# A change to a kernel

A Trainium2 kernel in Tile. Each change is traced through the code before it is run; then its result is given, and at the end why.

## The inputs

From the reference program:

~~~python
D_MODEL = 1024
BATCH = 1
SEQ = 256
DEPTH = 1
GRID_W = 64
CTX_LEN = 256
N_DIR = 2
CONV_K = 5
CHUNK = 64
EPS = 1e-6
FFN_RES = 0.5
D_FF = 2816
GDN_HEADS = 8
GDN_DK = 128
GDN_DV = 128
GDN_QK = GDN_HEADS * GDN_DK
GDN_V = GDN_HEADS * GDN_DV
MB_INNER = 2 * D_MODEL
MB_HEADDIM = 64
MB_HEADS = MB_INNER // MB_HEADDIM
MB_GROUPS = 2
MB_HPG = MB_HEADS // MB_GROUPS
MB_STATE = 128
MB_XBC = MB_INNER + 2 * MB_GROUPS * MB_STATE
IN_SIZES = (2 * GDN_QK + GDN_V, GDN_V, N_DIR * GDN_HEADS, N_DIR * GDN_HEADS, MB_INNER, MB_XBC, N_DIR * MB_HEADS, 2 * D_MODEL)
D_IN = 2 * GDN_QK + 2 * GDN_V + 2 * N_DIR * GDN_HEADS + MB_INNER + MB_XBC + N_DIR * MB_HEADS + 2 * D_MODEL
kernel_name = "hybrid_gdn_ssd_macaron_prefix"
_first_inputs = setup_inputs
_narrow_inputs = setup_inputs
~~~

The reference program's inputs, by name, type and shape:

~~~text
x: float32 [1, 256, 1024]
c: float32 [1, 1024]
ctx: float32 [1, 256, 1024]
c_ctx: float32 [1024]
w_ada: float32 [1, 1024, 9216]
b_ada: float32 [1, 9216]
norm_g: float32 [1, 3, 1024]
ffn_w_gu: float32 [1, 2, 1024, 5632]
ffn_w_down: float32 [1, 2, 2816, 1024]
w_in: float32 [1, 1024, 10848]
gdn_conv_w: float32 [1, 5, 3072]
gdn_A_log: float32 [1, 2, 8]
gdn_dt_bias: float32 [1, 2, 8]
gdn_norm_g: float32 [1, 128]
mb_conv_w: float32 [1, 5, 2560]
mb_conv_b: float32 [1, 2560]
mb_A_log: float32 [1, 2, 32]
mb_dt_bias: float32 [1, 2, 32]
mb_D: float32 [1, 32]
mb_norm_g: float32 [1, 2048]
w_branch_gdn: float32 [1, 1024, 1024]
w_branch_mb: float32 [1, 2048, 1024]
w_out: float32 [1, 1024, 1024]
final_g: float32 [1024]
~~~

## The kernel

This version passes the check below. Parts that the changes do not touch are left out, as marked.

~~~python
from contextlib import ExitStack
import concourse.bass as bass
import concourse.tile as tile
from concourse import mybir
F32 = mybir.dt.float32
F32R = mybir.dt.float32r
AF = mybir.ActivationFunctionType
ALU = mybir.AluOpType
AX = mybir.AxisListType
PSUM = bass.MemoryType.PSUM
DRAM = bass.MemoryType.DRAM
P = 128
D = 1024
KD = 8
NL = 256
NT = 512
FF = 2816
MF = 22
EPS = 1e-6
TF = (2, 3, 0, 1)
TB = (3, 2, 1, 0)
S4 = 16
BANKS = dict(mm=2, tr=1, ch=2, sd=1, mg=2)
NRAW, NHI, NLO = 4, 3, 3
TAGS = dict(tA=4, tS=3, tL=2, tM=2, tZ=2)
T4 = 2
NCV = 2
POOLC = lambda t, s: False
PLAN = """10/k3 block_decay k6 5/elim 18/g5 13/dts 20/v2 g10 v7 13/m0 14/m1 13/chain_start s0 s1 m2 m3 22/q9
    B_part 27/x17 25/lat_h 22/C_part 30/zB5 g17 zA9 chain_out 13/s2 s3 14/gdn_norm 15/ssd_pre h40 51/y0 gdn_out y1 70/mb_out"""
NG = 5
GQ = 0
SSE = "gvg"
EST = ("t4", "tt")
OFA = 0
WPR = 3
OSQ, YAL = "c4", "gggg"
F2A = ("ch", "sd")
F2T, W2L, HUT = ["mm", "mm", "mg", "mg", "tr", "ch"], "dve", "tZ"
CBT, S0T, XCT = "n8", "ring", "kt"
WAT = [("tt", "tt"), ("tt", "tt"), ("c4", "c4"), ("ring", "ring"), ("s4", "s4"), ("s4", "s4"), ("tt", "tt"), ("c4", "c4")]
DGA, DGB, DGM = "g", "av", "v"
PYD = ("sd", "tr")
XDT = "c4"
YOT = 'tA'
XWT = 'tS'
SSX = "vvvv"
SSY = "vv"
ZK = ()
ZV = 9
L2T = ('ch', 'tr')
GRT = ('c4', 'tt')
BG = (3, 0, 3)
WLO = ("dve", "dve")
TC_KW = dict(schedule_with_timeline_sim=True)
CHUNKS = ((8, 8, 6), (6, 6, 6, 4))
PASSES = (((0, 8), (8, 8), (16, 2), (18, 4)), ((0, 6), (6, 6), (12, 6), (18, 4)))
SQE = "gvgv"
NF = 3
LDA = 4
VL = XL = QL = ("dve",)
BL = ("dve",)
WOK = 0
WO0 = 0
MB4 = False
PSS = ("ch",)
PYO = ("mg", "ch")
L2A = (4,)
L2R = 2
WSP = ()
SQS = ("aaaa", "gaga")
KLO = ("dve", "dve")
KSP = 4
NB = (1, 3, 5, 7)
KCV = ("tt", 4)
PGT = ("sd",)
L2B = ("tr",)
KL = ("dve",)
MDE = 'vg'
BDE = "vg"
ADA_PE = [(0, 1), (2, 0)]
ADA_G = [(k, 1) for k in range(8)]
def body(tc, I, out, dbg=None):
    nc = tc.nc
    with ExitStack() as ctx:
        Kernel(tc, ctx, I, out, dbg).run()
class Ks:
    def __init__(self, kern, nk, n, name, dt=F32R, lazy=False, tag="s4"):
        w = min(nk, 1024 // n)
        self.new = lambda: (kern.s4 if tag == "s4" else kern.tt)([P, w, n], name, dt)
        self.t = [None if lazy else self.new() for _ in range(-(-nk // w))]
        self.w = w
    def __getitem__(self, k):
        if self.t[k // self.w] is None:
            self.t[k // self.w] = self.new()
        return self.t[k // self.w][:, k % self.w]
class Packed:
    def __init__(self, t):
        self.t = t
    def __getitem__(self, k):
        j = k // 2
        return self.t[j // 2 * 2][:, k % 2, NL * (j % 2):NL * (j % 2) + NL]
class Ring:
    def __init__(self, kern, nslots, name, tag="s4"):
        if tag == "s4":
            t = [kern.s4([P, 2, 512], f"{name}{i}") for i in range(nslots)]
        else:
            t = [kern.tp.tile([P, 2, 512], F32, tag=tag, bufs=nslots, name=f"{name}{i}") for i in range(nslots)]
        self.b = [x[:, j] for x in t for j in range(2)]
        self.i = 0
    def __call__(self, shape=None):
        a = self.b[self.i % len(self.b)]
        self.i += 1
        if shape is None:
            return a
        if len(shape) == 2:
            return a[:, 0:shape[1]]
        return a[:, 0:shape[1] * shape[2]].rearrange("p (a b) -> p a b", a=shape[1])
class Kernel:
    def __init__(self, tc, ctx, I, out, dbg):
        self.tc, self.nc, self.I, self.out = tc, tc.nc, I, out
        self.dbg = dbg or (lambda name, ap: None)
        pool = lambda name, bufs=1, **kw: ctx.enter_context(tc.tile_pool(name=name, bufs=bufs, **kw))
        self.cp = pool("const")
        self.wp = pool("wts")
        self.sp = pool("data")
        self.tp = pool("tmp")
        self.pm = pool("psm", space=PSUM)
        self.ps = pool("pss", space=PSUM)
        self.dp = pool("scr", space=DRAM)
        self.wprio = 2000000
        self.na = 0
        self.nst = 0
    def const(self, shape, name, dt=F32):
        return self.cp.tile(shape, dt, name=name)
    def load_const(self, name, shape, bcast=False):
        t = self.const(shape, name)
        src = self.I[name]
        self.nc.sync.dma_start(t, src.to_broadcast(shape) if bcast else src)
        return t
    def s4(self, shape, name, dt=F32):
        return self.sp.tile(shape, dt, tag="s4", bufs=S4, name=name)
    def prio(self, p):
        self.tc.cur_priority = 1000000 * p
    def t4(self, shape, name, dt=F32, bufs=3):
        return self.tp.tile(shape, dt, tag="t4", bufs=T4, name=name)
    def t2(self, shape, name, dt=F32, tag="tA"):
        return self.tp.tile(shape, dt, tag=tag, bufs=TAGS[tag], name=name)
    def mmp(self, shape=(P, 512), name="acc"):
        return self.pm.tile(list(shape), F32, tag="mm", bufs=BANKS["mm"], name=name)
    def mm4(self, i, shape=(P, 512), name="acc"):
        return self.mmp(shape, name) if i % 4 < 2 else self.smp(shape, name, "mg")
    def smp(self, shape=(P, 512), name="psx", tag="tr"):
        return self.ps.tile(list(shape), F32, tag=tag, bufs=BANKS[tag], name=name)
    def unit(self, src, eng="dve", ahead=True, slots=None):
        nc = self.nc
        n = src.shape[-1]
        keep, self.tc.cur_priority = self.tc.cur_priority, self.wprio if ahead else self.tc.cur_priority
        raw = self.raw([P, n], "raw")
        (nc.gpsimd if eng == "pool" and GQ else nc.sync).dma_start(raw, src)
        if slots:
            hi, lo = slots([P, n], "whk", F32R), slots([P, n], "wlk", F32R)
        else:
            hi = self.wp.tile([P, n], F32R, tag="whi", bufs=NHI, name="whi")
            lo = self.wp.tile([P, n], F32R, tag="wlo", bufs=NLO, name="wlo")
        nc.scalar.copy(hi, raw)
        w = n // (2 if eng in WSP or eng == "both" else 1)
        engs = dict(pool=[nc.gpsimd], dve=[nc.vector], both=[nc.gpsimd, nc.vector])[eng]
        for i, c in enumerate(range(0, n, w)):
            engs[i % len(engs)].tensor_tensor(lo[:, c:c + w], raw[:, c:c + w], hi[:, c:c + w].bitcast(F32), op=ALU.subtract)
        if ahead:
            self.wprio = self.tc.cur_priority
            self.tc.cur_priority = keep
        return hi, lo
    def raw(self, shape, name):
        return self.wp.tile(shape, F32, tag="raw", bufs=NRAW, name=name)
    def mm3(self, acc, wh, wl, xh, xl, start, stop):
        mm = self.nc.tensor.matmul
        mm(acc, wh, xh, start=start, stop=False)
        mm(acc, wh, xl, start=False, stop=False)
        mm(acc, wl, xh, start=False, stop=stop)
    def run(self):
        self.prio(1)
        self.setup()
        h = self.norm_h(0, NT, self.ada_first())
        self.ffn(0, h, NT, self.ada_rest())
        self.hF = self.const([P, KD, NL], "hF")
        self.mixer(self.norm_h(1, NT))
        self.ffn(1, None, NL, None)
        self.final()
    def setup(self):
        nc, I = self.nc, self.I
        cr = [self.t4([1, D], "crow") for _ in range(2)]
        for i in range(2):
            nc.scalar.dma_start(cr[i], I["crow"][:, i])
        spk = self.const([P, 112], "spk")
        nc.scalar.dma_start(spk, I["spk"])
        cT = spk[:, 0:16].rearrange("p (k s) -> p k s", s=2)
        self.norm_g = spk[:, 16:40].rearrange("p (i k) -> p i k", k=KD)
        self.b_ada = spk[:, 40:112]
        self.x = [Ks(self, KD, NL, "xl", F32), Ks(self, KD, NL, "xc", F32)]
        for i, n in enumerate(("xl", "xc")):
            for j in range(2):
                nc.sync.dma_start(self.x[i].t[j], I[n][:, 4 * j:4 * j + 4])
        ones = self.ones = self.const([P, P], "ones")
        nc.vector.memset(ones, 1.0)
        self.mhalf = self.const([P, 1], "mhalf")
        nc.vector.memset(self.mhalf, -0.5)
        self.cTs = self.const([P, KD, 2], "cTs")
        nc.scalar.activation(self.cTs, cT, AF.Silu)
        self.cs = [self.kt([P, D], "cs") for _ in range(2)]
        for i in range(2):
            for j in range(2):
                pc = self.mm4(2 * i + j)
                nc.tensor.matmul(pc, ones[0:1], cr[i][:, 512 * j:512 * j + 512], start=True, stop=True)
                nc.scalar.activation(self.cs[i][:, 512 * j:512 * j + 512], pc, AF.Silu)
        self.junk = self.t4([P, D], "junk")
        def tri(name, op, sign):
            t = self.const([P, P], name)
            nc.gpsimd.affine_select(out=t, in_=ones, pattern=[[-sign, P]], base=0, channel_multiplier=sign,
                                    compare_op=op, fill=0.0)
            return t
        self.ident = tri("ident", ALU.is_equal, 1)
        self.UT = tri("UT", ALU.is_ge, -1)
        self.LT = tri("LT", ALU.is_ge, 1)
        self.ada = [self.const([P, 72], "ada_l"), self.const([P, 40], "ada_c")]
    def ada_col(self, w, s, out, pool=False):
        if pool:
            pr = self.t4([P, D], "adap")
            self.nc.gpsimd.tensor_tensor(pr, w, self.cs[s], op=ALU.mult)
            self.nc.scalar.activation(pr, pr, AF.Copy, accum_out=out)
            return
        self.nc.vector.tensor_tensor_reduce(
            out=self.junk, in0=w, in1=self.cs[s], scale=1.0, scalar=0.0,
            op0=ALU.mult, op1=ALU.add, accum_out=out)
    def ada_first(self):
        nc, V = self.nc, self.nc.vector
        ad = self.const([P, KD, 2, 2], "ada0")
        sc = self.const([P, KD, 2], "sc0")
        pa = self.smp([P, KD, 2, 2], "pada", "ch")
        loads = []
        base = self.tc.cur_priority
        def load():
            k = len(loads)
            if k < KD:
                loads.append([self.tp.tile([P, 2, 512], F32, tag="ring", bufs=3, name="wada").rearrange("p a b -> p (a b)")
                              if t == "ring" else getattr(self, t)([P, D], "wada") for t in WAT[k]])
                keep, self.tc.cur_priority = self.tc.cur_priority, base + 100000 * k
                for c in range(2):
                    nc.sync.dma_start(loads[k][c], self.I["wada01"][k, c])
                self.tc.cur_priority = keep
        for k in range(LDA):
            load()
        for k in range(KD):
            w = loads[k]
            self.tc.cur_priority = base + 100000 * k + 100
            for c in range(2):
                if (k, c) in ADA_PE:
                    for q in range(KD):
                        nc.tensor.matmul(pa[:, k, c], w[c][:, q * P:q * P + P], self.cTs[:, q], start=q == 0, stop=q == KD - 1)
            for c in range(2):
                a = ad[:, k, c]
                b = self.b_ada[:, 8 * c + k:8 * c + k + 1].to_broadcast([P, 2])
                if (k, c) in ADA_PE:
                    V.tensor_tensor(a, pa[:, k, c], b, op=ALU.add)
                    continue
                self.ada_col(w[c], 0, a[:, 0:1])
                if (k, c) in ADA_G:
                    self.ada_col(w[c], 1, a[:, 1:2], True)
                else:
                    self.ada_col(w[c], 1, a[:, 1:2])
                V.tensor_tensor(a, a, b, op=ALU.add)
            V.scalar_tensor_tensor(out=sc[:, k], in0=ad[:, k, 1], scalar=1.0,
                                   in1=self.norm_g[:, 0, k:k + 1].to_broadcast([P, 2]), op0=ALU.add, op1=ALU.mult)
            load()
            self.tc.cur_priority = base + 100000 * k + 1000
            yield sc[:, k], ad[:, k, 0]
    def ada_rest(self):
        nc = self.nc
        def gen():
            for t in range(16, 72):
                w = self.raw([P, D], "wadat")
                nc.sync.dma_start(w, self.I["wadaT"][t - 16])
                for s in range(2 if t < 40 else 1):
                    self.ada_col(w, s, self.ada[s][:, t:t + 1], POOLC(t, s))
                if t in (23, 39, 47, 71):
                    lo = {23: 16, 39: 24, 47: 40, 71: 48}[t]
                    for s in range(2 if t < 40 else 1):
                        a = self.ada[s][:, lo:t + 1]
                        nc.vector.tensor_tensor(a, a, self.b_ada[:, lo:t + 1], op=ALU.add)
                yield
        return gen()
    def rsqrt(self, out, in_, scale, eps):
        self.nc.vector.tensor_scalar(out=out, in0=in_, scalar1=scale, scalar2=eps, op0=ALU.mult, op1=ALU.add)
        mh = self.mhalf
        if len(out.shape) == 3:
            mh = mh.rearrange("p (a o) -> p a o", o=1)
        self.nc.gpsimd.tensor_tensor(out, out, mh.to_broadcast(list(out.shape)), op=ALU.pow)
    def rstd_rows(self, streams, name, tag="sd"):
        nc = self.nc
        nt = 2 * len(streams)
        nst = self.nst
        ps = self.smp([P, nt], "pss", "sd")
        parts = []
        for i, s in enumerate(streams):
            a = self.t2([P, 2, NL], "sqa")
            b = self.t2([P, 2, NL], "sqb")
            if nt == 4:
                for j in range(4):
                    xj = self.x[s].t[j // 2][:, 2 * (j % 2):2 * (j % 2) + 2]
                    q = a if j == 0 else b
                    if SQS[i][j] == "a":
                        nc.scalar.activation(q, xj, AF.Square)
                    else:
                        nc.gpsimd.tensor_tensor(q, xj, xj, op=ALU.mult)
                    if j:
                        nc.vector.tensor_tensor(a, a, q, op=ALU.add)
                    if 0 < j < 3:
                        b = self.t2([P, 2, NL], "sqb", tag=("tM", "tZ", "tS", "tS")[2 * i + j - 1])
                nc.vector.tensor_tensor(a[:, 0], a[:, 0], a[:, 1], op=ALU.add)
                sums = (a[:, 0],)
            else:
                for k in range(KD):
                    q = a[:, 0] if k == 0 else b[:, k % 2]
                    nc.scalar.activation(q, self.x[s][k], AF.Square)
                    if 0 < k < KD - 1:
                        (nc.gpsimd if SQE[nst] == "g" else nc.vector).tensor_tensor(a[:, 0], a[:, 0], q, op=ALU.add)
                sums = (a[:, 0], q)
            self.nst += nt == 2
            nst = self.nst
            parts += [(q[:, t * P:t * P + P], 2 * i + t) for q in sums for t in range(2)]
        for i, (q, t) in enumerate(parts):
            nc.tensor.matmul(ps[:, t:t + 1], q, self.ones[:, 0:1], start=i == 0, stop=i == len(parts) - 1)
        r = self.const([P, nt], name)
        self.rsqrt(r, ps, 1.0 / D, EPS)
        pr = self.smp([P, nt * P], "psr", tag)
        for t in range(nt):
            nc.tensor.matmul(pr[:, t * P:t * P + P], r[:, t:t + 1].to_broadcast([P, P]), self.ident, start=True, stop=True)
        return pr
    def mod_cols(self, i, n):
        ns = n // NL
        sc = self.const([P, KD, ns], f"sc{i}")
        sh = self.const([P, KD, ns], f"sh{i}")
        self.sh2 = sh
        for s in range(ns):
            a = self.ada[s]
            self.nc.vector.scalar_tensor_tensor(out=sc[:, :, s], in0=a[:, 24 * i + 8:24 * i + 16], scalar=1.0,
                                                in1=self.norm_g[:, i], op0=ALU.add, op1=ALU.mult)
            self.nc.vector.tensor_copy(sh[:, :, s], a[:, 24 * i:24 * i + 8])
        for k in range(KD):
            yield sc[:, k], sh[:, k]
    def norm_h(self, i, n, mods=None):
        nc = self.nc
        hH = Ks(self, KD, n, f"hH{i}", F32R, True)
        hL = Ks(self, KD, n, f"hL{i}", F32R, True)
        if i == 1:
            groups = [((s,), self.rstd_rows((s,), f"rstd{i}{s}", "ch")) for s in (1, 0)]
        else:
            ss = (0, 1) if n == NT else (0,)
            groups = [(ss, self.rstd_rows(ss, f"rstd{i}"))]
        if i == 2:
            rrow = self.t2([P, NL], "rrow", tag="tL")
            nc.scalar.copy(rrow, groups[0][1])
            yield rrow
            mods = self.mods2
        mods = list(self.mod_cols(i, n)) if mods is None else mods
        for ss, r in groups:
            g0 = NL * ss[0]
            g1 = g0 + NL * len(ss)
            for k, (sc, sh) in enumerate(mods):
                t = self.t2([P, g1 - g0], "ht")
                for s in ss:
                    a, b = NL * s, NL * s + NL
                    u = t[:, a - g0:b - g0]
                    nc.vector.scalar_tensor_tensor(out=u, in0=self.x[s][k], scalar=sc[:, s:s + 1],
                                                   in1=r[:, a - g0:b - g0], op0=ALU.mult, op1=ALU.mult)
                    nc.scalar.activation(hH[k][:, a:b], u, AF.Identity, bias=sh[:, s:s + 1])
                    if i == 1 and s == 0:
                        nc.scalar.activation(self.hF[:, k], u, AF.Identity, bias=sh[:, s:s + 1])
                    nc.vector.scalar_tensor_tensor(out=hL[k][:, a:b], in0=u, scalar=sh[:, s:s + 1],
                                                   in1=hH[k].bitcast(F32)[:, a:b], op0=ALU.add, op1=ALU.subtract)
                yield hH, hL, k, slice(g0, g1)
    def scaled_h(self):
        nc = self.nc
        mods = self.mods2 = list(self.mod_cols(2, NL))
        sh = self.sh2
        N1 = NL + 2
        H = [self.s4([P, 3, N1], f"xH{j}", F32R) for j in range(3)]
        L = [self.s4([P, 3, N1], f"xL{j}", F32R) for j in range(3)]
        for j in range(3):
            n = min(3, KD - 3 * j)
            src = sh[:, 3 * j:3 * j + n, 0:1].to_broadcast([P, n, 2])
            nc.scalar.copy(H[j][:, 0:n, NL:N1], src)
            nc.vector.tensor_tensor(L[j][:, 0:n, NL:N1], src, H[j].bitcast(F32)[:, 0:n, NL:N1], op=ALU.subtract)
        for k, (sc, _) in enumerate(mods):
            h, l = H[k // 3][:, k % 3], L[k // 3][:, k % 3]
            nc.scalar.activation(h[:, 0:NL], self.x[0][k], AF.Copy, scale=sc[:, 0:1])
            nc.vector.scalar_tensor_tensor(out=l[:, 0:NL], in0=self.x[0][k], scalar=sc[:, 0:1],
                                           in1=h.bitcast(F32)[:, 0:NL], op0=ALU.mult, op1=ALU.subtract)
            yield h, l, k
    def all_h(self, gen):
        for hH, hL, k, cols in gen:
            pass
        return hH, hL
    def normed(self, acc):
        u = self.t2([P, NL], "hu", tag=HUT)
        b = self.t2([P, 1], "hb", tag=HUT)
        self.nc.vector.tensor_tensor(u, acc[:, 0:NL], self.rrow, op=ALU.mult)
        self.nc.scalar.copy(b, acc[:, NL:NL + 1])
        return u, b
    def ffn(self, i, hg_, n, bg):
        nc, I = self.nc, self.I
        wgu, wdn = I[f"wgu{i}"], I[f"wdn{i}"]
        streams = [(0, 0, NL)] + ([(1, NL, NT)] if n == NT else [])
        gcol = 16 if i == 0 else 64
        hg = []
# ... lines 417 to 419 left out
        if nf:
            tags = ["mm", "mm", "mg", "mg", "tr", "ch"] if i == 0 else F2T
            w = n + 2 * i
            first = [self.mmp([P, w]) if t == "mm" else self.smp([P, w], "acc", t) for t in tags[:nf]]
# ... lines 424 to 441 left out
        spare = list(F2A)
        for ch in CHUNKS[i]:
            aH, aL = Ks(self, ch, n, "aH"), Ks(self, ch, n, "aL", tag="tt")
            for m in range(ch):
                if first:
                    acc, first = first[0:2], first[2:]
# ... lines 448 to 474 left out
            if m0 == 0:
                for s, a, b in streams:
                    g = self.const([P, KD], f"hg{i}{s}")
                    nc.vector.tensor_scalar(out=g, in0=self.ada[s][:, gcol:gcol + 8], scalar1=0.5, scalar2=None,
                                            op0=ALU.mult)
                    hg.append(g)
            for k0, nk in ((k0, nk) for k0, nk in PASSES[i] if m0 <= k0 < m0 + ch):
                units = {}
                for grp in ([(1,), (0,)] if i == 0 and k0 + nk == MF else [tuple(range(len(streams)))]):
                    g0, g1 = NL * grp[0], NL * grp[-1] + NL
                    for t in range(8 * nk):
# ... lines 486 to 498 left out
                        if k == nk - 1:
                            for s in grp:
                                xs = self.x[s][m]
                                nc.vector.scalar_tensor_tensor(out=xs, in0=acc[:, NL * s - g0:NL * s - g0 + NL], scalar=hg[s][:, m:m + 1],
                                                               in1=xs, op0=ALU.mult, op1=ALU.add)
            m0 += ch
        if bg is not None:
            for _ in bg:
                pass
    def final(self):
        nc = self.nc
        fg = self.fg
        r = self.rstd_rows((0,), "rstdf")
        for k in range(KD):
            nc.scalar.activation(self.x[0][k], self.x[0][k], AF.Copy, scale=fg[:, k:k + 1])
        for j in range(4):
            y = self.t2([P, 2, NL], "y")
            nc.vector.tensor_tensor(y, self.x[0].t[j // 2][:, 2 * (j % 2):2 * (j % 2) + 2],
                                    r.rearrange("p (o n) -> p o n", o=1).to_broadcast([P, 2, NL]), op=ALU.mult)
            (nc.sync, nc.scalar)[j % 2].dma_start(self.out[:, 2 * j:2 * j + 2], y)
    def proj(self, name, u, hH, hL, n, lo="dve"):
        wh, wl = self.unit(self.I[name][u], lo)
        acc = self.mmp([P, n])
        for k in range(KD):
            sl = slice(k * P, k * P + P)
            self.mm3(acc, wh[:, sl], wl[:, sl], hH[k][:, 0:n], hL[k][:, 0:n], k == 0, k == KD - 1)
        return acc
    def whole(self, src):
        keep, self.tc.cur_priority = self.tc.cur_priority, self.wprio
        raw = self.raw([P, src.shape[-1]], "raw")
        self.nc.sync.dma_start(raw, src)
        self.wprio = self.tc.cur_priority
        self.tc.cur_priority = keep
        return raw
    def projf(self, name, u):
        w = self.whole(self.I[name][u])
        acc = self.mmp([P, NL])
        for k in range(KD):
            self.nc.tensor.matmul(acc, w[:, k * P:k * P + P], self.hF[:, k], start=k == 0, stop=k == KD - 1)
        return acc
    def conv_silu(self, acc, n, cw, outt=None, bias=None, cv=None):
        nc = self.nc
        R = n // 64
        cv = cv or self.cv
        buf = self.cbuf[self.ncb % len(self.cbuf)]
        self.ncb += 1
        a3 = acc.rearrange("p (r c) -> p r c", c=64)
        nc.scalar.copy(buf[:, 0:R, 2:66], a3)
        if R == 8:
            nc.scalar.copy(buf[:, 5:8, 0:2], a3[:, 4:7, 62:64])
            nc.scalar.copy(buf[:, 4:7, 66:68], a3[:, 5:8, 0:2])
        u = cv([P, n])
        u3 = u.rearrange("p (r c) -> p r c", c=64)
# ... lines 552 to 560 left out
    def mixer(self, hg):
        nc, I = self.nc, self.I
        wu = [self.abd_unit()] + [self.unit(I["wk"][h], KLO[h], slots=(self.c4, self.t4)[h]) for h in range(2)]
        accs = [self.mmp([96, NT]), self.mmp(), self.smp(name="acc", tag="mg")]
        late = []
        for hH, hL, k, cols in hg:
            for i, ((wh, wl), a) in enumerate(zip(wu, accs)):
# ... lines 568 to 572 left out
                else:
                    self.mm3(*arg)
        for _, _, arg in sorted(late, key=lambda x: x[:2]):
            self.mm3(*arg)
        self.hH, self.hL = hH, hL
        self.xsd = self.dp.tile([P, KD, NL], F32, name="xsd")
# ... lines 579 to 584 left out
        self.cv = Ring(self, NCV, "cv")
        take = lambda g, n=1: [next(g, None) for _ in range(n)]
        zB, zA, g, k = self.zB_gen(), self.zA_gen(), self.g_gen(), self.keys(accs[1:])
        G = dict(k=k, g=g, zB=zB, zA=zA, v=self.values(), x=self.xs_gen(), q=self.q_gen(), h=self.ssd_all())
        T = {}
# ... lines 590 to 609 left out
    def mix_setup(self):
        nc, V = self.nc, self.nc.vector
        self.ncb = self.ne = 0
        self.cbuf = [self.const([P, 8, 68], f"cbuf{i}") for i in range(2)]
        for b in self.cbuf:
            nc.gpsimd.memset(b, 0.0)
        cp = self.t2([P, 265], "cpk")
        nc.sync.dma_start(cp, self.I["cpk"])
        cc = self.const([P, 265], "cc")
        V.tensor_scalar(out=cc[:, 0:241], in0=cp[:, 0:241], scalar1=0.5, scalar2=None, op0=ALU.mult)
# ... lines 620 to 628 left out
        dt = lambda shape, name: self.dp.tile(shape, F32, name=name)
# ... lines 630 to 640 left out
    def abd_unit(self):
        nc = self.nc
        keep, self.tc.cur_priority = self.tc.cur_priority, self.wprio
        raw = self.raw([P, KD * 96], "rawabd")
        nc.sync.dma_start(raw, self.I["wabd"])
        wh = self.wp.tile([P, KD * 96], F32R, tag="whi", bufs=NHI, name="whabd")
        nc.scalar.copy(wh, raw)
        wl = self.wp.tile([P, KD * 96], F32R, tag="wlo", bufs=NLO, name="wlabd")
        nc.vector.tensor_tensor(wl, raw, wh.bitcast(F32), op=ALU.subtract)
        self.wprio = self.tc.cur_priority
        self.tc.cur_priority = keep
        return wh, wl
    def softplus(self, sp, e, z2, x):
        nc, V = self.nc, self.nc.vector
        V.tensor_scalar(out=e, in0=x, scalar1=-1.0, scalar2=None, op0=ALU.mult)
        V.tensor_tensor(e, e, x, op=ALU.min)
        nc.scalar.activation(e, e, AF.Exp)
        V.tensor_scalar(out=sp, in0=e, scalar1=2.0, scalar2=None, op0=ALU.add)
        V.reciprocal(sp, sp)
        V.tensor_tensor(e, e, sp, op=ALU.mult)
        V.tensor_tensor(z2, e, e, op=ALU.mult)
        V.tensor_scalar(out=sp, in0=z2, scalar1=1.0 / 17, scalar2=None, op0=ALU.mult)
        for q in (15, 13, 11, 9, 7, 5, 3):
            V.scalar_tensor_tensor(out=sp, in0=sp, scalar=1.0 / q, in1=z2, op0=ALU.add, op1=ALU.mult)
        V.scalar_tensor_tensor(out=sp, in0=sp, scalar=1.0, in1=e, op0=ALU.add, op1=ALU.mult)
        V.tensor_scalar(out=x, in0=x, scalar1=0.0, scalar2=None, op0=ALU.max)
        V.scalar_tensor_tensor(out=sp, in0=sp, scalar=2.0, in1=x, op0=ALU.mult, op1=ALU.add)
    def abdt(self, acc):
        nc, V, I = self.nc, self.nc.vector, self.I
        C = self.const
        mm = nc.tensor.matmul
        ct = self.t2([96, NT], "abdc", tag="tM")
        nc.scalar.copy(ct, acc)
        pab = self.smp([P, 4, 96], "pab", "sd")
        for t in range(4):
            nc.tensor.transpose(pab[:, t], ct[:, t * P:t * P + P], self.ident[0:96, 0:96])
# ... lines 677 to 685 left out
        V.tensor_scalar(out=alog, in0=alog, scalar1=-1.0, scalar2=None, op0=ALU.mult)
        gb = self.t2([P, 64], "gb", tag="tM")
        sel = [self.t2([P, 16, 4, 2], f"sel{i}", tag="tL") for i in range(2)]
        for q in sel:
            nc.gpsimd.memset(q, 0.0)
        halves = slice(0, 64), slice(64, P)
        gc = gb.rearrange("p (t u) -> p t u", t=4)
# ... lines 693 to 699 left out
        V.tensor_scalar(out=bt, in0=bt, scalar1=1.0, scalar2=None, op0=ALU.add)
        V.reciprocal(bt, bt)
        V.tensor_scalar(out=nbt, in0=bt, scalar1=-1.0, scalar2=None, op0=ALU.mult)
# ... lines 703 to 709 left out
        for hb, hs in enumerate(halves):
            V.tensor_copy(sel[0][hs, :, :, hb], pc[hs, 0].rearrange("p t u -> p u t"))
        pr = self.smp([P, 3, P], "prow", "mg")
        nc.tensor.transpose(pr[0:64, 0], gb, self.ident)
        for i, q in enumerate(sel):
            q = q.rearrange("p u t b -> p (u t b)")
            nc.tensor.transpose(pr[:, 1 + i], q, self.ident)
        rows = self.t2([64, P], "rows", tag="tM")
        nc.scalar.copy(rows, pr[0:64, 0])
        nc.scalar.dma_start(self.gsd, rows)
        self.gn, self.nb = C([P, 64], "gn"), C([P, 64], "nb")
        for i, q in ((1, self.gn), (2, self.nb)):
            V.tensor_reduce(out=q, in_=pr[:, i].rearrange("p (b c) -> p c b", b=2), op=ALU.add, axis=AX.X)
        V.tensor_scalar(out=self.gn[64:P], in0=self.gn[64:P], scalar1=-1.0, scalar2=None, op0=ALU.mult)
        self.gcA = C([P, 4, 16], "gcA")
# ... lines 725 to 727 left out
        V.tensor_scalar(out=ngc, in0=gc, scalar1=-1.0, scalar2=None, op0=ALU.mult)
        neg = self.neg = C([P, 4, 16], "neg")
        nc.scalar.activation(neg, gc, AF.Exp)
        V.tensor_scalar(out=neg, in0=neg, scalar1=-1.0, scalar2=None, op0=ALU.mult)
# ... lines 732 to 737 left out
    def dts(self):
        nc, V = self.nc, self.nc.vector
        C = self.const
        mm = nc.tensor.matmul
        x = self.t2([P, 4, 64], "dtx", tag="tZ")
        e = self.t2([P, 4, 64], "dte", tag="tZ")
        z2 = self.t2([P, 4, 64], "dtz", tag="tL")
        V.tensor_copy(x, self.xdt)
        dt = self.dt = self.xdt
        self.softplus(dt, e, z2, x)
        g = self.t2([P, 4, 64], "dtg", tag="tL")
        V.tensor_tensor(g, dt, self.alog[:, 16:80].rearrange("p (o c) -> p o c", o=1).to_broadcast([P, 4, 64]), op=ALU.mult)
        pc = self.smp([P, 2, 4, 64], "pcd", "mg")
# ... lines 751 to 756 left out
        V.tensor_copy(gt, pc[:, 1])
        pr = self.smp([P, P], "prow", "mg")
        nc.tensor.transpose(pr, gc[:, 0:2].rearrange("p t c -> p (t c)"), self.ident)
        rw = self.t2([P, P], "rows_a", tag="tL")
        nc.scalar.activation(rw, pr, AF.Copy, scale=-1.0)
        nc.scalar.dma_start(self.asd, rw)
    def l2(self, src, n, dst, scale, eps, tags=("tr", "tr"), buf=None):
        nc, V = self.nc, self.nc.vector
# ... lines 765 to 769 left out
        r = self.tp.tile([P, nt], F32, tag="l2r", bufs=L2R, name="l2r")
        if nt in L2A:
            for t in range(nt):
                nc.scalar.activation(sq[:, t], pv[:, t], AF.Square, accum_out=r[:, t:t + 1])
        else:
            nc.scalar.activation(sq, pv, AF.Square)
# ... lines 776 to 780 left out
        for t in range(nt):
            nc.tensor.transpose(pb[:, t * P:t * P + P], tok[:, t], self.ident)
        nc.scalar.copy(dst, pb)
        return tok
    def keys(self, accs):
        nc = self.nc
        N = self.N = self.n8([P, 2, 32, 32], "N")
        cv = Ring(self, KCV[1], "kcv", KCV[0])
        kb = Ring(self, 3, "kb", "ring")
        for h in range(8):
            acc = accs[h] if h < len(accs) else self.proj("wk", h, self.hH, self.hL, NT, KL[h % len(KL)])
            s = self.conv_silu(acc, NT, self.cwg[:, 8 + h], cv=cv)
            kT = self.t2([P, NT], "kT", tag="tS")
            tok = self.l2(s, NT, kT, 1.0, EPS, ("ch", L2B[h % len(L2B)]), kb)
            nc.scalar.dma_start(self.kTsc[:, :, h].rearrange("t p c -> p t c"), kT.rearrange("p (t c) -> p t c", t=4))
            nc.scalar.dma_start(self.ksc[:, :, h].rearrange("t p c -> p t c"), tok)
# ... lines 797 to 800 left out
            G = kb([P, 4, P])
            nc.scalar.copy(G, pg)
            nc.sync.dma_start(self.Gsd[h, :, 0:P].rearrange("t r c -> r t c"), G)
            if h in NB:
# ... lines 805 to 810 left out
    def block_decay(self):
        nc, G = self.nc, self.nc.gpsimd
        gn, nb = self.gn, self.nb
        BS, BM = (nc.vector if c == "v" else G for c in BDE)
        self.D = []
        for sb in range(2):
            D = self.c4([P, 32, 32], "D")
            row, col = self.bc(gn[:, 32 * sb:32 * sb + 32], 32, 32), self.rep(gn[:, 32 * sb:32 * sb + 32], 32)
            BS.tensor_tensor(D, row, col, op=ALU.subtract)
            G.affine_select(out=D, in_=D, pattern=[[1, 32], [-1, 32]], base=0, channel_multiplier=0,
                            compare_op=ALU.is_gt, fill=-1e30)
            nc.scalar.activation(D, D, AF.Exp)
            BM.tensor_tensor(D, D, self.bc(nb[:, 32 * sb:32 * sb + 32], 32, 32), op=ALU.mult)
            self.D.append(D)
    def decay(self, t, d):
# ... lines 826 to 829 left out
        E = self.c4([P, 8, P], "E")
        s = -1 if d == 0 else 1
        nc.gpsimd.affine_select(out=E, in_=gr, pattern=[[0, 8], [-s, P]], base=0, channel_multiplier=s,
                                compare_op=ALU.is_ge, fill=-1e30)
        for h in range(8):
# ... lines 835 to 837 left out
    def tt(self, shape, name, dt=F32):
        return self.tp.tile(shape, dt, tag="tt", bufs=4, name=name)
    def kt(self, shape, name):
        return self.tp.tile(shape, F32, tag="kt", bufs=2, name=name)
    def c4(self, shape, name, dt=F32):
        return self.tp.tile(shape, dt, tag="c4", bufs=2, name=name)
    @staticmethod
    def bc(ap, n, w):
        return ap.rearrange("p (h o) -> p h o", o=1).to_broadcast([ap.shape[0], n, w])
    @staticmethod
    def rep(ap, n):
        return ap.rearrange("p (o c) -> p o c", o=1).to_broadcast([ap.shape[0], n, ap.shape[1]])
    def n8(self, shape, name):
        return self.sp.tile(shape, F32, tag="n8", bufs=1, name=name)
    def elim(self):
        nc, V, N = self.nc, self.nc.vector, self.N
# ... lines 854 to 865 left out
    def tok_major(self, s, dst, name):
        nc = self.nc
        pv = self.smp([P, 4, P], "ptm")
        for t in range(4):
            nc.tensor.transpose(pv[:, t], s[:, t * P:t * P + P], self.ident)
        xt = self.t2([P, 4, P], name)
        nc.scalar.copy(xt, pv)
        nc.scalar.dma_start(dst, xt)
    def values(self):
        for h in range(8):
            acc = self.proj("wv", h, self.hH, self.hL, NT, VL[h % len(VL)])
            s = self.conv_silu(acc, NT, self.cwg[:, 16 + h])
            self.tok_major(s, self.vsc[:, :, h].rearrange("t p c -> p t c"), "vt")
            yield
    def lat_h(self):
        nc = self.nc
        for i, X in enumerate((self.hH, self.hL)):
            for j in (0, 2):
                dst, src = X.t[j][:, :, NL:NT], X.t[j + 1].bitcast(F32)[:, :, 0:NL]
                if i:
                    nc.vector.tensor_copy(dst, src)
                else:
                    nc.scalar.copy(dst, src)
        self.hH, self.hL = Packed(self.hH.t), Packed(self.hL.t)
    def q_gen(self):
        qT = self.qT = Ks(self, 8, NL, "qT", F32)
        for h in range(8):
            acc = self.proj("wq", h, self.hH, self.hL, NL, QL[h % len(QL)])
            s = self.conv_silu(acc, NL, self.cwg[:, h])
            self.l2(s, NL, qT[h], 128.0, 128.0 * EPS)
            yield
    def xs_gen(self):
        for m in range(16):
            acc = self.proj("wxs", m, self.hH, self.hL, NT, XL[m % len(XL)])
            s = self.conv_silu(acc, NT, self.cwm[:, m], None, self.cbias[:, m:m + 1])
            self.tok_major(s, self.xsc[:, :, m * P:m * P + P].rearrange("t p c -> p t c"), "xst")
            yield
    def B_part(self):
        nc = self.nc
        BT = self.BT = self.s4([P, 2, NT], "BT")
        BC = self.s4([P, 1024], "BC")
        self.CT = BC[:, 0:512].rearrange("p (g n) -> p g n", g=2)
        Btok = self.Btok = BC[:, 512:1024].rearrange("p (t g n) -> p t g n", t=2, g=2)
        for gi in range(2):
            acc = self.proj("wBC", gi, self.hH, self.hL, NT)
            self.conv_silu(acc, NT, self.cwm[:, 16 + gi], BT[:, gi], self.cbias[:, 16 + gi:17 + gi])
            pv = self.smp([P, 2, P], "pB")
            for t in range(2):
                nc.tensor.transpose(pv[:, t], BT[:, gi, NL + t * P:NL + t * P + P], self.ident)
            nc.scalar.copy(Btok[:, :, gi], pv)
    def C_part(self):
        for gi in range(2):
            acc = self.projf("wBC", 2 + gi)
            self.conv_silu(acc, NL, self.cwm[:, 18 + gi], self.CT[:, gi], self.cbias[:, 18 + gi:19 + gi])
    def zB_gen(self):
        nc, V = self.nc, self.nc.vector
# ... lines 922 to 937 left out
    def zA_gen(self):
        nc, V = self.nc, self.nc.vector
        for m in range(8):
            acc = self.projf("wzA", m)
            th = self.t2([P, NL], "zth", tag="tZ")
            nc.scalar.activation(th, acc, AF.Tanh, scale=0.5)
            V.scalar_tensor_tensor(out=th, in0=th, scalar=1.0, in1=acc, op0=ALU.add, op1=ALU.mult)
            nc.scalar.dma_start(self.zAsc[m], th)
            yield
    def g_gen(self):
        for m in range(16):
            acc = self.projf("wg", m)
            th = self.t2([P, NL], "gth", tag="tZ")
            self.nc.scalar.activation(th, acc, AF.Tanh, scale=0.5)
            self.nc.scalar.dma_start(self.gsc[m], th)
            yield
    def merge(self, s):
        nc, V = self.nc, self.nc.vector
        tiles = (TF[s], TB[s])
# ... lines 957 to 959 left out
        TT = [self.tt([P, 8, P], f"TT{d}") for d in range(2)]
        TD = self.t2([P, 8, 64], "TD", tag="tM")
# ... lines 962 to 966 left out
        Lm = self.tp.tile([P, 16, 96], F32, tag="lm", bufs=1, name="Lm")
        L21, L10 = Lm[:, :, 0:64], Lm[:, :, 64:96]
        RA, RB = self.t4([P, 16, 64], "RA"), self.t2([P, 16, 32], "RB", tag="tL")
        q4 = [slice(32 * i, 32 * i + 32) for i in range(4)]
        c2 = [slice(0, 32), slice(32, 64)]
        part = lambda d, q: TD[q4[q], :, c2[q % 2]] if d == 0 else TT[1][q4[q], :, q4[q]]
        for d in range(2):
            t = tiles[d]
# ... lines 975 to 985 left out
        MS, MM = (V if c == "v" else nc.gpsimd for c in MDE)
# ... lines 987 to 1009 left out
        for q in (0, 2):
            nc.scalar.copy(B1[q4[q]], pw[q4[q]])
        for q in (0, 2):
            for d in range(2):
                for h in range(8):
                    mm(px[q4[q + 1], d, h], B1[q4[q], d, h], part(d, q)[:, h], start=True, stop=True)
        for q in (0, 2):
            nc.scalar.copy(TD[q4[q + 1], :, c2[0]], px[q4[q + 1], 0])
            V.tensor_copy(TT[1][q4[q + 1], :, q4[q]], px[q4[q + 1], 1])
        t0, t1 = tiles
# ... lines 1020 to 1025 left out
        Z = Lm[:, :, 0:64].rearrange("p (d h) c -> p d h c", d=2)
# ... lines 1027 to 1033 left out
        for h in range(8):
            mm(pb[lo, h], L21[hi, 8 + h], Wt[:, h], start=True, stop=True)
        nc.scalar.copy(Z[lo, 0], pf[lo])
        nc.scalar.copy(Z[lo, 1], pb[lo])
        pf, pb = (self.smp([P, 8, 64], f"pTu{d}", "mg") for d in range(2))
        for h in range(8):
# ... lines 1040 to 1042 left out
        V.tensor_tensor(TT[0][lo, :, hi], pf[lo], bc(nbt[lo, t0, 0:8], 8, 64), op=ALU.mult)
        nc.scalar.activation(TT[1][hi, :, lo], pb[hi], AF.Copy, scale=-1.0)
        return TT
    def chain_start(self):
        self.ch = Ring(self, 3, "ch", "ring")
        self.S = self.n8([P, 16, P], "S")
    def chain_out(self):
        self.o = [self.s4([P, 8, P], f"o{t}") for t in range(2)]
        for t in range(2):
            self.nc.gpsimd.memset(self.o[t], 0.0)
    def chain_step(self, s, TT):
        nc, V = self.nc, self.nc.vector
        ch, S, bc = self.ch, self.S, self.bc
        lat = s >= 2
        for d in range(2):
# ... lines 1058 to 1062 left out
            if lat:
                QK, Qi = self.decay(t, d)
                for q in range(2):
                    hq = slice(4 * q, 4 * q + 4)
                    pq = self.smp([P, 4, P], "pq", "ch")
                    for j in range(4):
                        h = 4 * q + j
# ... lines 1070 to 1072 left out
                for j in range(2):
                    hs = slice(4 * j, 4 * j + 4)
                    nc.gpsimd.tensor_tensor(Qi[:, hs], Qi[:, hs], self.qT.t[j][:, :, ts], op=ALU.mult)
            hqs = [slice(4 * q, 4 * q + 4) for q in range(2)]
            vt = [ch([P, 4, P]) for _ in range(2)]
            for q in range(2):
                nc.sync.dma_start(vt[q], self.vsc[t, :, hqs[q]])
            if s < 3:
                kt = [ch([P, 4, P]) for _ in range(2)]
                for q in range(2):
                    nc.sync.dma_start(kt[q], self.ksc[t, :, hqs[q]])
            if s > 0:
                pp = [self.smp([P, 4, P], "pP", "ch") for _ in range(2)]
                for q in range(2):
                    u0 = 8 * d + 4 * q
# ... lines 1088 to 1093 left out
            for q in range(2):
                us = slice(8 * d + 4 * q, 8 * d + 4 * q + 4)
                pn = self.smp([P, 4, P], "pn", "ch")
                for j in range(4):
                    nc.tensor.matmul(pn[:, j], TT[d][:, 4 * q + j], vt[q][:, j], start=True, stop=True)
                if s < 3:
                    V.tensor_tensor(vt[q], pn, bc(self.wk[:, t, us], 4, P), op=ALU.mult)
                if lat:
                    vn.append(ch([P, 4, P]))
                    if d == 0:
                        nc.scalar.copy(vn[q], pn)
                    else:
                        V.tensor_tensor(vn[q], pn, bc(self.bt[:, t, us], 4, P), op=ALU.mult)
            if lat:
                for q in range(2):
                    po = self.smp([P, 4, P], "po", "ch")
                    for j in range(4):
                        h = 4 * q + j
                        nc.tensor.matmul(po[:, j], Qi[:, h], S[:, 8 * d + h], start=True, stop=False)
                        nc.tensor.matmul(po[:, j], QK[:, h], vn[q][:, j], start=False, stop=True)
                    oo = self.o[t][:, hqs[q]]
                    if s == 2:
                        nc.scalar.copy(oo, po)
                    else:
                        V.tensor_tensor(oo, po, oo, op=ALU.add)
            if s < 3:
                for q in range(2):
                    u0 = 8 * d + 4 * q
                    pS = self.smp([P, 4, P], "pS", "ch")
                    for j in range(4):
                        nc.tensor.matmul(pS[:, j], kt[q][:, j], vt[q][:, j], start=True, stop=True)
                    if s == 0:
                        nc.scalar.copy(S[:, u0:u0 + 4], pS)
                    else:
                        for j in range(4):
                            V.scalar_tensor_tensor(out=S[:, u0 + j], in0=S[:, u0 + j], scalar=self.egt[:, t, u0 + j:u0 + j + 1],
                                                   in1=pS[:, j], op0=ALU.mult, op1=ALU.add)
    def gdn_norm(self):
        nc, V = self.nc, self.nc.vector
        o, bc = self.o, self.bc
        rs = self.const([P, 2, 8], "ors")
        for t in range(2):
            sq = getattr(self, OSQ)([P, 8, P], "osq")
            nc.scalar.activation(sq, o[t], AF.Square)
            V.tensor_reduce(out=rs[:, t], in_=sq, op=ALU.add, axis=AX.X)
        self.rsqrt(rs, rs, 1.0 / 128, EPS)
        for t in range(2):
            V.tensor_tensor(o[t], o[t], bc(rs[:, t], 8, P), op=ALU.mult)
    def gdn_out(self):
        nc, V = self.nc, self.nc.vector
# ... lines 1144 to 1146 left out
        for h2 in range(4):
            pv = self.smp([P, 2, NL], "pya", "ch")
            for j in range(2):
                for t in range(2):
# ... lines 1151 to 1164 left out
    def ssd_pre(self):
        nc, V = self.nc, self.nc.vector
# ... lines 1167 to 1199 left out
        BT, CT = self.BT, self.CT
# ... lines 1201 to 1210 left out
    def ssd_off(self, gi, hf):
        nc, V, G = self.nc, self.nc.vector, self.nc.gpsimd
# ... lines 1213 to 1215 left out
        EW, ED, EO = (V if c == "v" else G for c in SSE)
        xg = getattr(self, XCT)([P, 2, 512], "xct")
        nc.sync.dma_start(xg, self.xsc[2:4, :, x0:x0 + 512].rearrange("t p c -> p t c"))
        if S0T == "ring":
            S0 = self.tp.tile([P, 2, 512], F32, tag="ring", bufs=3, name="S0")
        elif S0T == "lm":
            S0 = self.tp.tile([P, 16, 96], F32, tag="lm", bufs=1, name="S0").rearrange("p a b -> p (a b)")[:, 0:1024]
# ... lines 1223 to 1257 left out
    def ssd_diag(self, gi, hf, t):
        nc, V, G = self.nc, self.nc.vector, self.nc.gpsimd
# ... lines 1260 to 1264 left out
        E = []
# ... lines 1266 to 1270 left out
        A, B = E
# ... lines 1272 to 1296 left out
        py = self.smp([P, 8, 64], "pyd", PYD[t])
# ... lines 1298 to 1300 left out
    def ssd_gate(self, gi, hf):
        nc, V = self.nc, self.nc.vector
        y, xl = self.yx[gi, hf]
        for t in range(2):
            zt = self.t2([P, 512], "zt", tag="tL")
            nc.sync.dma_start(zt, self.zsc[t, 2 * gi + hf])
            V.tensor_tensor(y[:, t], y[:, t], zt, op=ALU.mult)
            nc.scalar.activation(zt, y[:, t], AF.Square, accum_out=self.rsum[:, t, gi, hf:hf + 1])
    def ssd_norm(self, gi):
        V = self.nc.vector
        r = self.const([P, 2], f"yr{gi}")
        V.tensor_tensor(r, self.rsum[:, :, gi, 0], self.rsum[:, :, gi, 1], op=ALU.add)
        self.rsqrt(r, r, 1.0 / 1024, 4 * EPS)
        for hf in range(2):
            y = self.yx[gi, hf][0]
            for t in range(2):
                V.tensor_scalar(out=y[:, t], in0=y[:, t], scalar1=r[:, t:t + 1], scalar2=None, op0=ALU.mult)
# ... lines 1318 to 1337 left out
        nc, V = self.nc, self.nc.vector
# ... lines 1339 to 1354 left out
        nc, V, I = self.nc, self.nc.vector, self.I
# ... lines 1356 to 1374 left out
        V.tensor_scalar(out=gm, in0=self.ada[0][:, 40:48], scalar1=0.5, scalar2=None, op0=ALU.mult)
# ... lines 1376 to 1392 left out
def _tiles(w, pairs):
    import numpy as np
    K, M = w.shape
    t = w.reshape(K // 128, 128, M // 128, 128)
    n = len(pairs) // 8
    o = np.empty((n, 128, 8, 128), w.dtype)
    for i, (m, k) in enumerate(pairs):
        o[i // 8, :, i % 8] = t[k, :, m]
    return o.reshape(n, 128, 1024)
def layout(inp):
    import numpy as np
    A = {}
# ... lines 1405 to 1450 left out
def kernel(**inputs):
# ... lines 1452 to 1456 left out
    I = {n: nc.dram_tensor("in_" + n, a.shape, mybir.dt.from_np(a.dtype), kind="ExternalInput").ap()
         for n, a in arrays.items()}
    out = nc.dram_tensor("out_0", (128, 8, 256), F32, kind="ExternalOutput").ap()
# ... lines 1460 to 1465 left out
~~~

## The check

Each version is built for the chip and then run in the instruction-level simulator with its race detector on. The run must end, and the outputs must be finite and agree with the reference within bounds. A version can fail by a data race, a semaphore race, a deadlock, NaN or inf, wrong values, a read of memory that it has not written, or a refusal by the build. The simulator fills memory that was never written with NaN and refuses most reads of bytes that still belong to an earlier tile. Tile gives a tile its slot at its first write; tiles of one tag take their slots in the order in which the code first writes them, while other ready work may be reordered; a deadlock over slots is found when the kernel is built.

## Change 1, to the kernel above

~~~diff
--- before.py
+++ after.py
@@ -25,7 +25,6 @@
 TAGS = dict(tA=4, tS=3, tL=2, tM=2, tZ=2)
 T4 = 2
 NCV = 2
-POOLC = lambda t, s: False
 PLAN = """10/k3 block_decay k6 5/elim 18/g5 13/dts 20/v2 g10 v7 13/m0 14/m1 13/chain_start s0 s1 m2 m3 22/q9
     B_part 27/x17 25/lat_h 22/C_part 30/zB5 g17 zA9 chain_out 13/s2 s3 14/gdn_norm 15/ssd_pre h40 51/y0 gdn_out y1 70/mb_out"""
 NG = 5
@@ -78,8 +77,7 @@
 KL = ("dve",)
 MDE = 'vg'
 BDE = "vg"
-ADA_PE = [(0, 1), (2, 0)]
-ADA_G = [(k, 1) for k in range(8)]
+ADA_PE = [(k, c) for k in range(8) for c in range(2) if c or k < 4]
 def body(tc, I, out, dbg=None):
     nc = tc.nc
     with ExitStack() as ctx:
@@ -224,12 +222,7 @@
         self.UT = tri("UT", ALU.is_ge, -1)
         self.LT = tri("LT", ALU.is_ge, 1)
         self.ada = [self.const([P, 72], "ada_l"), self.const([P, 40], "ada_c")]
-    def ada_col(self, w, s, out, pool=False):
-        if pool:
-            pr = self.t4([P, D], "adap")
-            self.nc.gpsimd.tensor_tensor(pr, w, self.cs[s], op=ALU.mult)
-            self.nc.scalar.activation(pr, pr, AF.Copy, accum_out=out)
-            return
+    def ada_col(self, w, s, out):
         self.nc.vector.tensor_tensor_reduce(
             out=self.junk, in0=w, in1=self.cs[s], scale=1.0, scalar=0.0,
             op0=ALU.mult, op1=ALU.add, accum_out=out)
@@ -237,7 +230,6 @@
         nc, V = self.nc, self.nc.vector
         ad = self.const([P, KD, 2, 2], "ada0")
         sc = self.const([P, KD, 2], "sc0")
-        pa = self.smp([P, KD, 2, 2], "pada", "ch")
         loads = []
         base = self.tc.cur_priority
         def load():
@@ -253,22 +245,20 @@
             load()
         for k in range(KD):
             w = loads[k]
-            self.tc.cur_priority = base + 100000 * k + 100
+            self.tc.cur_priority = base + 100000 * (k - 1) + 100
+            pa = self.smp([P, 2, 2], "pada", ("ch", "sd")[k % 2])
             for c in range(2):
                 if (k, c) in ADA_PE:
                     for q in range(KD):
-                        nc.tensor.matmul(pa[:, k, c], w[c][:, q * P:q * P + P], self.cTs[:, q], start=q == 0, stop=q == KD - 1)
+                        nc.tensor.matmul(pa[:, c], w[c][:, q * P:q * P + P], self.cTs[:, q], start=q == 0, stop=q == KD - 1)
             for c in range(2):
                 a = ad[:, k, c]
                 b = self.b_ada[:, 8 * c + k:8 * c + k + 1].to_broadcast([P, 2])
                 if (k, c) in ADA_PE:
-                    V.tensor_tensor(a, pa[:, k, c], b, op=ALU.add)
+                    V.tensor_tensor(a, pa[:, c], b, op=ALU.add)
                     continue
                 self.ada_col(w[c], 0, a[:, 0:1])
-                if (k, c) in ADA_G:
-                    self.ada_col(w[c], 1, a[:, 1:2], True)
-                else:
-                    self.ada_col(w[c], 1, a[:, 1:2])
+                self.ada_col(w[c], 1, a[:, 1:2])
                 V.tensor_tensor(a, a, b, op=ALU.add)
             V.scalar_tensor_tensor(out=sc[:, k], in0=ad[:, k, 1], scalar=1.0,
                                    in1=self.norm_g[:, 0, k:k + 1].to_broadcast([P, 2]), op0=ALU.add, op1=ALU.mult)
@@ -282,7 +272,7 @@
                 w = self.raw([P, D], "wadat")
                 nc.sync.dma_start(w, self.I["wadaT"][t - 16])
                 for s in range(2 if t < 40 else 1):
-                    self.ada_col(w, s, self.ada[s][:, t:t + 1], POOLC(t, s))
+                    self.ada_col(w, s, self.ada[s][:, t:t + 1])
                 if t in (23, 39, 47, 71):
                     lo = {23: 16, 39: 24, 47: 40, 71: 48}[t]
                     for s in range(2 if t < 40 else 1):
~~~

### Trace

1. Hunks in order.
 - Hunk 1 removes `POOLC`.
 - Hunk 2 sets `ADA_PE` to all `(k, 1)` plus `(k, 0)` for k < 4, and removes `ADA_G`.
 - Hunk 3 drops the `pool` branch of `ada_col`, and with it the `t4` tile `adap`.
 - Hunk 4 removes the one PSUM tile `pa` of shape [P, 8, 2, 2], tag "ch".
 - Hunk 5 moves each k's priority 100000 earlier. It creates a fresh `pa` of [P, 2, 2] per k, tag "ch" for even k and "sd" for odd k. Indices become `pa[:, c]`.
 - Hunk 6 drops the fourth argument of `ada_col` in `ada_rest`.

2. Removed names. `POOLC` was used only in `ada_rest` and `ADA_G` only in `ada_first`; both uses are gone from the printed code. The remaining printed `ada_col` calls pass three arguments, matching `def ada_col(self, w, s, out)`. `POOLC` was constantly False, so `ada_rest` is unaltered. Closed.

3. `t4` use. With `adap` gone, `t4` loses eight tiles. In `setup` the two `crow` tiles and `junk` remain, with T4 = 2: `junk` waits for a `crow` to be released, and both `crow` tiles are read only by the matmuls in `setup`. None of those reads depends on `junk`. Closed.

4. Operand legality of the new matmuls. `w[c][:, q*P:q*P+P]` is a [128, 128] fp32 SBUF operand and `self.cTs[:, q]` is [128, 2] in SBUF, written by the Silu activation in `setup`. The output `pa[:, c]` is [128, 2] fp32, 8 bytes inside one 2 KiB bank. The add reads one PSUM tensor, `pa[:, c]`, and `b` from SBUF (`b_ada`), so the limit of one PSUM input for VectorE is kept.

5. Do the two accumulation groups in one `pa` disturb each other? For k = 0, c = 0 runs q = 0..7 to completion, then c = 1 starts with `start=q == 0`. The Trainium skill's PSUM page says that such a start clears the bank's written bits but not its data. Group c = 0 is already complete and gets no further matmul, so its sums stay. For k = 5 only c = 1 is in `ADA_PE`; `pa[:, 0]` is neither written nor read, because c = 0 goes through `ada_col` on both streams. Both columns of `ad[:, k, c]` are written either way. Closed on values.

6. Weight loads. `load()` issues k = 0..3 at first (LDA = 4) and one more after each k. `loads[k]` still holds both halves before use. Readers of each load change from VectorE/GpSimd to TensorE, all within the same k, so the releases hang on that k's work. What remains is whether each k can finish, which depends on `pa`.

7. Who else holds tag "sd"? `BANKS = dict(mm=2, tr=1, ch=2, sd=1, mg=2)`: one slot of "sd" against two of "ch". `pa` uses `smp`, thus pool `self.ps`, `bufs=BANKS["sd"]` = 1. In the same pool, `rstd_rows` has `ps = self.smp([P, nt], "pss", "sd")` and `pr = self.smp([P, nt * P], "psr", tag)`, with the default `tag="sd"`.

8. Which tag does the first norm use? `run` builds `self.norm_h(0, NT, self.ada_first())`. With i = 0 the code takes the `else` branch: `ss = (0, 1)` and `self.rstd_rows(ss, f"rstd{i}")`, no tag given. So `psr` is in "sd", [128, 512] fp32, a full bank, and `rstd_rows` returns that PSUM tile itself. The copy into SBUF (`rrow`) happens only for i == 2, so here `r` stays in PSUM.

9. Order of first writes in "sd". Both functions are generators. On the first `next`, `norm_h` runs `rstd_rows` in full: it writes `pss`, then `psr`. Only then does `for k, (sc, sh) in enumerate(mods)` draw from `ada_first`, because `mods` is not None and is not made a list. The code order for "sd" is therefore `pss`, `psr`, `pada` of k = 1, of k = 3, of k = 5, of k = 7. `pss` is released after `rsqrt` reads it, so `psr` can take the slot.

10. First trip, k = 0. `pa` is in "ch", which has two slots. Matmuls for c = 0 and c = 1 run, the adds fill `ad[:, 0]`, `sc[:, 0]` is formed, and `norm_h` reads `r[:, 0:256]` and `r[:, 256:512]` with `sc[:, s:s + 1]`. This trip needs only the slot of "ch" and `psr`; it completes.

11. Trip k = 1. `("ch", "sd")[1]` gives "sd". The first matmul into `pa[:, 0]` is its first write and needs the only "sd" slot. That slot holds `psr`. `psr` is released after all of its accessors, and these include the `scalar_tensor_tensor` with `in1=r[:, a - g0:b - g0]` for k = 1 through k = 7.

12. Can the k = 1 read of `r` occur without `pa` of k = 1? It takes `scalar=sc[:, s:s + 1]`, where `sc[:, 1]` is computed from `ad[:, 1, 1]`. `(1, 1)` is in `ADA_PE`, so `ad[:, 1, 1]` comes from `V.tensor_tensor(a, pa[:, c], b, op=ALU.add)`. That add needs the matmuls into the `pa` that has no slot. The cycle closes: `pa`(k = 1) waits for the release of `psr`; the release waits for the k = 1 read of `r`; the read waits for `sc[:, 1]`; that waits for `pa`(k = 1).

13. Could the lowered priority, `base + 100000 * (k - 1) + 100`, let `pa`(k = 1) go before `psr`? Priority reorders ready work, but tiles of one tag are first written in code order, and step 9 puts `psr` earlier. Priority therefore does not break the cycle. The previous version had no such edge: its single `pa` was in "ch", apart from `psr`.

14. Could the omitted `ffn` lines alter it? They consume `hg_`, but the order inside `norm_h` and `ada_first`, and the readers of `psr`, are all printed. The k = 1 read is a registered access of `psr` as soon as the generator is drawn to k = 1, which every full pass over eight k must do.

15. The even trips: `pada` of k = 0, 2, 4, 6 uses "ch" with two slots; each is released by its own adds. No cycle there.

16. Weighing. Values, shapes and operand rules of the new matmuls hold. The alternation into "sd" meets a one-slot tag whose holder, `psr`, lives until k = 7, and the newcomer at k = 1 is needed to free it. It is independent of timing, and would be met while slots are scheduled, before any simulation. The forecast is a slot deadlock found at the build.

Verdict before the run: it deadlocks (chance of passing: 3 in 100).

### Result

The version deadlocked.

~~~text
DeadlockException: Deadlock detected!
Tile pada_236 (needed by I-237, InstMatmult from kernel.py::253) is waiting for a slot of tag 'sd' of pool 'pss' (bufs=1); all of that tag's slots are held by psr_156.
Tile whi_428 (needed by I-430, InstTensorCopy from kernel.py::164) is waiting for a slot of tag 'whi' (without tag= or offset=, a tile's tag is its name) of pool 'wts' (bufs=3); all of that tag's slots are held by whi_269, whi_326, whi_381.
Tile raw_613 (needed by I-614, InstDMACopy from kernel.py::158) is waiting for a slot of tag 'raw' (without tag= or offset=, a tile's tag is its name) of pool 'wts' (bufs=4); all of that tag's slots are held by raw_426, raw_471, raw_518, raw_563.
If the tiles on a line above must be live at the same time, raise bufs= for their tag or give some of them another tag.
  line 1450, in kernel: with tile.TileContext(nc, schedule_with_timeline_sim=True) as tc:
~~~

## Trying a fix

Step 12 of the trace found this fault: pada_236 is the k = 1 `pa`, the message's 'sd' (bufs=1) is the one-slot tag of step 7, and psr_156 is its holder. Keeping every `pa` in "ch", with two slots, breaks the cycle; the whi and raw lines are likely knock-on waits.

~~~diff
--- before.py
+++ after.py
@@ -247,5 +247,5 @@
             w = loads[k]
             self.tc.cur_priority = base + 100000 * (k - 1) + 100
-            pa = self.smp([P, 2, 2], "pada", ("ch", "sd")[k % 2])
+            pa = self.smp([P, 2, 2], "pada", "ch")
             for c in range(2):
                 if (k, c) in ADA_PE:
~~~

Each `pa` is released by its own adds, so the next one can take its slot without waiting for `psr`. If the `ffn` lines put one accumulator in "ch", the second slot still serves all eight trips. The main risk is the layout of `wada01`: its left-out lines likely follow `ADA_PE`, but a fixed list there would give wrong values. The earlier priorities should leave tag order intact. A pass is likely. Chance of passing: 85 in 100.

The patched version passed the check.

The run confirms that with every `pa` in "ch" the kernel builds and passes the check; it was not run on a chip. The patch cures the fault. It gives up the alternation over "ch" and "sd"; matmuls, priorities and removals stay. The forecast's `wada01` layout is a guess at left-out lines. Giving the i = 0 `rstd_rows` call another tag is another place, untried.

## Why change 1 failed

A tag's tiles are first written in code order, as the check states, and a slot frees only after all accessors of its tile. When all slots of its tag are held, a new tile must therefore not feed a read on which the release that it waits for depends. Before the change one `pa` served all k from a tag apart from the norm's row, so no such dependence existed.

On a chip. The build stops while the instructions are being ordered, so no program exists and nothing reaches a chip.

The trace in hindsight. The forecast was right; steps 7 to 12 decided it.

Step 3 is false: "`t4` loses eight tiles". `(0, 1)` was in the old `ADA_PE` and left by `continue`, so seven `adap` tiles are lost.

Step 6 is false: "Readers of each load change from VectorE/GpSimd to TensorE". `(0, 1)` and `(2, 0)` were already on TensorE, and c = 0 for k = 4 to 7 stays on VectorE, so ten of sixteen change.

Step 14 touches left-out `ffn` lines, but the cycle rests on printed ones. The failing result bears out step 13: the lowered priority did not break the cycle. The patched version keeps that priority and passes.

To carry over. When a tile is moved to another tag, list that tag's holders and all their readers, and check that at least one slot is free or can be freed without a value computed from the newcomer; generators make this order easy to miss.
